# A change to a kernel

A Trainium2 kernel in Tile. Each change is traced through the code before it is run; then its result is given, and at the end why.

## The inputs

From the reference program:

~~~python
D_MODEL = 1024
BATCH = 1
SEQ = 1024
DEPTH = 1
MEM_LEN = 256
D_MIX = D_MODEL
D_SGU = D_MIX // 2
SGU_HEADS = 4
SGU_HEAD_DIM = D_SGU // SGU_HEADS
CHUNK = 128
D_RWKV = D_MIX - D_SGU
RWKV_HEAD_DIM = 64
RWKV_HEADS = D_RWKV // RWKV_HEAD_DIM
DECAY_LORA = 64
ICL_LORA = 64
C_SGU = 3 * D_SGU
C_RWKV = 4 * D_RWKV + DECAY_LORA + ICL_LORA
C_IN = C_SGU + C_RWKV
XATTN_HEADS = 4
XATTN_HEAD_DIM = D_MODEL // XATTN_HEADS
RMS_EPS = 1e-6
LN_EPS = 1e-5
GN_EPS = 64e-5
kernel_name = 'hybrid_sgu_rwkv7_memxattn'
_first_inputs = setup_inputs
~~~

The reference program's inputs, by name, type and shape:

~~~text
x: float32 [1, 1024, 1024]
mem: float32 [1, 256, 1024]
ln_mix_g: float32 [1, 1024]
w_in: float32 [1, 1024, 3712]
sgu_ln_g: float32 [1, 512]
sgu_ln_b: float32 [1, 512]
sgu_ws: float32 [1, 4, 128, 128]
sgu_bs: float32 [1, 4, 128]
sgu_out_g: float32 [1, 512]
rw_mu: float32 [1, 2176]
rw_w0: float32 [1, 512]
rw_w2: float32 [1, 64, 512]
rw_a0: float32 [1, 512]
rw_a2: float32 [1, 64, 512]
rw_k_k: float32 [1, 512]
rw_k_a: float32 [1, 512]
rw_r_k: float32 [1, 8, 64]
rw_gn_g: float32 [1, 512]
rw_gn_b: float32 [1, 512]
w_out: float32 [1, 1024, 1024]
ln_x_g: float32 [1, 1024]
ln_mem_g: float32 [1, 1024]
w_q: float32 [1, 1024, 1024]
w_kv: float32 [1, 1024, 2048]
w_o: float32 [1, 1024, 1024]
ln_f_g: float32 [1024]
~~~

## The kernel

This version passes the check below. Parts that the changes do not touch are left out, as marked.

~~~python
from contextlib import ExitStack
import math
import concourse.bass as bass
import concourse.tile as tile
from concourse import mybir
from concourse._compat import with_exitstack
F32 = mybir.dt.float32
F32R = mybir.dt.float32r
AF = mybir.ActivationFunctionType
ALU = mybir.AluOpType
AX = mybir.AxisListType
PSUM = bass.MemoryType.PSUM
DRAM = bass.MemoryType.DRAM
P = 128
T = 1024
KT = 8
HT = 512
C = 64
NC = HT // C
NPAIR = 4
LOGA = math.exp(-0.5)
SHIFT = 19.4
CST = {}
_o = 0
for _n, _w in (("ident", 128), ("blk", 128), ("blk2", 2), ("mask_r", 64), ("mask_a", 64),
               ("m16", 64), ("m32", 64), ("causal", 128), ("ones", 128),
               ("id16", 256), ("rmask", 512)):
    CST[_n] = (_o, _w)
    _o += _w
CST_W = _o
CST_1 = CST["id16"][0]
VEC = {}
_o = 0
for _n, _w in (("ln_mix", 8), ("mu", 17), ("w0", 4), ("a0", 4), ("k_k", 4), ("k_a", 4), ("r_k", 4),
               ("gn_g", 4), ("gn_b", 4), ("s_lng", 4), ("s_lnb", 4), ("s_og", 4), ("ln_x", 8), ("ln_mem", 8)):
    VEC[_n] = (_o, _w)
    _o += _w
VEC_W = _o
@with_exitstack
def tile_hybrid_block(ctx: ExitStack, tc: tile.TileContext, x, xT, memT, cst_d, vec_d, w_sv, w_blk, w2_d, a2_d,
                      wsT_d, bs_d, w_out_d, w_qT_d, w_kv_d, w_o_d, lnf_d, out):
# ... lines 42 to 48 stand in the diff
    psC = ctx.enter_context(tc.tile_pool(name="psC", bufs=1, space=PSUM))
    dram = ctx.enter_context(tc.tile_pool(name="dram", bufs=1, space=DRAM))
    def mm_ps():
        return psA.tile([P, 512], F32, name="mm")
    def co_ps():
        return psB.tile([P, 512], F32, name="co")
    def cb_ps():
        return psB.tile([P, 512], F32, name="cb")
    def ce_ps():
# ... lines 58 to 64 stand in the diff
        return cst[:, o:o + w]
    def vc(n, i):
        o, _ = VEC[n]
        return vec[:, o + i:o + i + 1]
    def vcs(n):
        o, w = VEC[n]
        return vec[:, o:o + w]
    ident = cs_("ident")
    ones = cs_("ones")
    mhalf = const.tile([P, 16], F32, name="mhalf")
    nc.gpsimd.memset(mhalf, -0.5)
    shiftp = const.tile([P, 2], F32, name="shiftp")
    nc.gpsimd.memset(shiftp[:, 0:1], SHIFT)
    nc.gpsimd.memset(shiftp[:, 1:2], -SHIFT)
    der = const.tile([P, 17 + 7 * 4], F32, name="der")
    d_mu = der[:, 0:17]
    d_w0, d_a0, d_ka, d_1ka, d_gg, d_gb, d_og = [der[:, 17 + 4 * i:21 + 4 * i] for i in range(7)]
    nc.vector.tensor_scalar(out=d_mu, in0=vcs("mu"), scalar1=-1.0, scalar2=1.0, op0=ALU.mult, op1=ALU.add)
# ... lines 83 to 88 stand in the diff
        n = src.shape[-1] if len(src.shape) == 2 else None
        t = pool.tile([P, 16], F32, name="rs_t")[:, 0:n]
        nc.vector.tensor_scalar(out=t, in0=src, scalar1=scale, scalar2=eps, op0=ALU.mult, op1=ALU.add)
        nc.gpsimd.tensor_tensor(out=dst, in0=t, in1=mhalf[:, 0:n], op=ALU.pow)
# ... lines 93 to 131 stand in the diff
    ml = mk_p.tile([P, KT, 256], F32R, name="ml")
    mbc = mk_p.tile([P, 256], F32, name="mbc")
    def kv_block(b, halves):
        ps = mm_ps()
        for g, (hi, lo) in enumerate(halves):
            for k in range(4):
                kk = 4 * g + k
                mm3(ps[:, 0:256], hi[:, k, :], lo[:, k, :], mh[:, kk, :], ml[:, kk, :], kk == 0, kk == 7)
        kv = mk_p.tile([P, 256], F32, name="kv", bufs=2)
# ... lines 141 to 177 stand in the diff
            ps = mm_ps()
            ts = slice(h * HT, (h + 1) * HT)
# ... lines 180 to 200 stand in the diff
            mv = sg_p.tile([P, 2], F32, name="bmv", bufs=2)
            nc.vector.bn_stats(out=st, in_=vg)
            nc.vector.bn_aggr(out=mv, in_=st)
            rs = sg_p.tile([P, 1], F32, name="brs", bufs=2)
            rsqrt_small(rs, mv[:, 1:2], 1.0, 1e-5, sg_p)
            nc.vector.tensor_scalar(out=vn[:, i, :], in0=vg, scalar1=mv[:, 0:1], scalar2=rs,
                                    op0=ALU.subtract, op1=ALU.mult)
        wsm = sg_p.tile([P, 4, P], F32, name="wsm")
        nc.sync.dma_start(out=wsm, in_=wsT_d)
        nc.vector.tensor_tensor(out=wsm, in0=wsm, in1=cs_("causal").unsqueeze(1).broadcast_to([P, 4, P]), op=ALU.mult)
        bsb = sg_p.tile([P, 4, P], F32, name="bsb")
        nc.sync.dma_start(out=bsb, in_=bs_d.unsqueeze(0).broadcast_to([P, 4, P]))
        w1 = co_ps()
        nc.tensor.matmul(w1, ones, wsm.rearrange("p h t -> p (h t)"), start=True, stop=True)
# ... lines 215 to 221 stand in the diff
            sg = sg_p.tile([P, T], F32, name="sg", bufs=2)
            def u_evac(h, ps, ut=ut):
                nc.scalar.activation(out=ut[:, h * HT:(h + 1) * HT], in_=ps, func=AF.Gelu)
            def g_evac(h, ps, sg=sg):
                th = sg_p.tile([P, HT], F32, name="gth", bufs=2)
                nc.scalar.activation(out=th, in_=ps, func=AF.Tanh, scale=0.5)
                nc.vector.scalar_tensor_tensor(out=sg[:, h * HT:(h + 1) * HT], in0=th, scalar=1.0, in1=ps,
                                               op0=ALU.add, op1=ALU.mult)
            z_block(j, u_evac)
            z_block(4 + j, g_evac)
            for h in range(2):
                ts = slice(h * HT, (h + 1) * HT)
                sv = co_ps()
                for c in range(4):
                    nc.tensor.matmul(sv[:, c * P:(c + 1) * P], vn[:, 4 * h + c, j * P:(j + 1) * P], wsm[:, j, :],
                                     start=True, stop=True)
                qq = q[:, j, ts]
                nc.vector.scalar_tensor_tensor(out=qq.rearrange("p (c t) -> p c t", c=4),
                                               in0=sv.rearrange("p (c t) -> p c t", c=4), scalar=vc("s_lng", j),
                                               in1=bsb[:, j, :].unsqueeze(1).broadcast_to([P, 4, P]),
                                               op0=ALU.mult, op1=ALU.add)
                nc.vector.tensor_tensor(out=qq, in0=qq, in1=ut[:, ts], op=ALU.mult)
                if j == 0:
                    nc.scalar.activation(out=acc[:, ts], in_=qq, func=AF.Square)
                else:
                    sq = sg_p.tile([P, HT], F32, name="ssq", bufs=2)
                    nc.scalar.activation(out=sq, in_=qq, func=AF.Square)
# ... lines 249 to 261 stand in the diff
    with tc.tile_pool(name="rw", bufs=1) as rw:
        cst2 = rw.tile([P, CST_W - CST_1], F32, name="cst2")
        nc.sync.dma_start(out=cst2, in_=cst_d[:, CST_1:CST_W])
        id16 = cst2[0:64, 0:256].rearrange("p (a b) -> p a b", a=16)
        rmask = cst2[:, 256:768]
        st_t = [rw.tile([P, P], F32, name=f"state{i}") for i in range(2)]
        for t in st_t:
            nc.gpsimd.memset(t, 0.0)
        nt_scr = [dram.tile([2, NC, C + 1, C], F32, name=f"nt_scr{i}") for i in range(2)]
        t_img = [dram.tile([2, NC, C + 1, C], F32, name=f"t_img{i}") for i in range(2)]
        zero = rw.tile([P, 520], F32, name="zero", tag="E")
        nc.gpsimd.memset(zero, 0.0)
        for d in t_img:
            nc.sync.dma_start(out=bass.AP(tensor=d.tensor, offset=d.offset, ap=[[520, P], [1, 520]]), in_=zero)
# ... lines 276 to 279 left out
        for i, wd in enumerate((w2_d, a2_d)):
            raw = rw.tile([P, 512], F32, name="lraw", tag="th1")
            nc.sync.dma_start(out=raw[0:64], in_=wd)
            nc.sync.dma_start(out=raw[64:128], in_=wd)
            nc.scalar.copy(out=whi[i], in_=raw)
            rows = slice(64 * i, 64 * i + 64)
            nc.vector.tensor_tensor(out=wlo[rows], in0=raw[rows], in1=whi[i][rows].bitcast(F32), op=ALU.subtract)
        carry = {}
        def shift_evac(b, h, ps, dst):
            t1 = rw.tile([P, HT + 1], F32, name="t1")
# ... lines 290 to 293 left out
            nc.scalar.activation(out=t1[:, 1:HT + 1], in_=ps, func=AF.Copy, scale=vc("mu", b))
            if h == 0:
                carry[b] = rw.tile([P, 1], F32, name="carry", bufs=2)
                nc.gpsimd.tensor_copy(out=carry[b], in_=t1[:, HT:HT + 1])
            nc.vector.scalar_tensor_tensor(out=dst, in0=ps, scalar=d_mu[:, b:b + 1], in1=t1[:, 0:HT],
                                           op0=ALU.mult, op1=ALU.add)
        zwa = rw.tile([P, T], F32, name="zwa", tag="bkt")
        z_block(8, lambda h, ps: shift_evac(0, h, ps, zwa[:, h * HT:(h + 1) * HT]))
        lstk = []
        for i in range(2):
            f = rw.tile([64, T], F32, name="lf", tag="avt", bufs=2)
            stk = rw.tile([P, T], F32R, name=f"lstk{i}")
            if i == 0:
                nc.scalar.activation(out=f, in_=zwa[0:64], func=AF.Tanh)
            else:
                nc.scalar.copy(out=f, in_=zwa[64:128])
            rh, rl = slice(64 * i, 64 * i + 64), slice(64 - 64 * i, 128 - 64 * i)
            nc.scalar.copy(out=stk[rh], in_=f)
            if i == 0:
                nc.vector.tensor_tensor(out=stk[rl], in0=f, in1=stk[rh].bitcast(F32), op=ALU.subtract)
            else:
                nc.vector.tensor_tensor(out=stk[rl], in0=zwa[64:128], in1=stk[rh].bitcast(F32), op=ALU.subtract)
            lstk.append(stk)
        state = {"i": 0}
        c3 = lambda t: t.rearrange("p (c t) -> p c t", c=NC)
        def elementwise(p, h, u):
            r, k, v = u["r"], u["k"], u["v"]
            ts = slice(h * HT, (h + 1) * HT)
            pc = slice(p * P, (p + 1) * P)
            th = []
            for i in range(2):
                ps = ce_ps()
                rows = slice(64 * i, 64 * i + 64)
                nc.tensor.matmul(ps, whi[i][:, pc], lstk[i][:, ts], start=True, stop=False)
                nc.tensor.matmul(ps, wlo[rows, pc], lstk[i][rows, ts], start=False, stop=True)
                t = rw.tile([P, HT], F32, name=f"th{i}")
                nc.scalar.activation(out=t, in_=ps, func=AF.Tanh, scale=0.5, bias=(d_w0, d_a0)[i][:, p:p + 1])
                th.append(t)
            thw, tha = th
            nc.vector.tensor_scalar(out=thw, in0=thw, scalar1=0.5, scalar2=0.5, op0=ALU.mult, op1=ALU.add)
            cs = rw.tile([P, HT], F32, name="cs")
            nc.vector.tensor_tensor_scan(out=cs, data0=rmask, data1=thw, initial=0.0, op0=ALU.mult, op1=ALU.add)
            E = rw.tile([P, NC, C + 1], F32, name="E")
            nc.gpsimd.memset(E[:, :, 0:1], math.exp(SHIFT))
            nc.scalar.activation(out=E[:, :, 1:C + 1], in_=c3(cs), func=AF.Exp, scale=-LOGA, bias=shiftp[:, 0:1])
            dc = rw.tile([P, NC], F32, name="dc", bufs=2)
            nc.scalar.activation(out=dc, in_=cs[:, C - 1::C], func=AF.Exp, scale=-LOGA)
            nc.scalar.activation(out=cs, in_=cs, func=AF.Exp, scale=LOGA, bias=shiftp[:, 1:2])
            ei = c3(cs)
            kk = rw.tile([P, HT], F32, name="kk")
            nc.scalar.activation(out=kk, in_=k, func=AF.Copy, scale=vc("k_k", p))
            sq = thw
            nc.scalar.activation(out=sq, in_=kk, func=AF.Square)
            n2 = ce_ps()
            for i in range(4):
                nc.tensor.matmul(n2[:, 2 * i:2 * i + 2], sq[:, i * P:(i + 1) * P], cs_("blk2"), start=True, stop=True)
            dn = rw.tile([P, 8], F32, name="dn")
            nc.vector.tensor_scalar(out=dn, in0=n2[:, 0:8], scalar1=1e-24, scalar2=-2.0, op0=ALU.max, op1=ALU.mult)
            nc.vector.reciprocal(out=dn, in_=dn)
            db = sq
# ... lines 354 to 360 stand in the diff
            nc.vector.tensor_tensor(out=arv[:, :, 1, :], in0=c3(kk), in1=E[:, :, 0:C], op=ALU.mult)
            nc.vector.scalar_tensor_tensor(out=kk, in0=tha, scalar=1.0, in1=kk, op0=ALU.add, op1=ALU.mult)
            nc.vector.tensor_tensor(out=kk, in0=kk, in1=cs, op=ALU.mult)
            bk = rw.tile([P, NC, 2, C], F32, name="bk")
            nc.vector.tensor_tensor(out=bk[:, :, 0, :], in0=c3(kk), in1=c3(dps), op=ALU.mult)
            nc.vector.tensor_scalar(out=tha, in0=tha, scalar1=d_ka[:, p:p + 1], scalar2=d_1ka[:, p:p + 1],
                                    op0=ALU.mult, op1=ALU.add)
            nc.vector.tensor_tensor(out=k, in0=k, in1=tha, op=ALU.mult)
            nc.vector.tensor_tensor(out=bk[:, :, 1, :], in0=c3(k), in1=ei, op=ALU.mult)
# ... lines 370 to 376 stand in the diff
            arv, bk = u["arv"], u["bk"]
            gr = rw.tile([P, NC, 2, C], F32, name="gr", bufs=2)
            an = rw.tile([P, NC, C], F32, name="an", bufs=2)
            nt1 = rw.tile([P, NC, C], F32, name="nt1", bufs=2)
            ak1 = rw.tile([P, NC, C], F32, name="ak1", bufs=2)
            m_r = cs_("mask_r").unsqueeze(1).broadcast_to([P, 4, C])
            m_a = cs_("mask_a").unsqueeze(1).broadcast_to([P, 4, C])
            for hh in (1, 0):
                for g4 in range(2):
                    sl = slice(4 * g4, 4 * g4 + 4)
                    ps = co_ps().rearrange("p (c x t) -> p c x t", c=4, x=2)
                    for c in range(4):
                        cc = 4 * g4 + c
                        nc.tensor.matmul(ps[:, c, :, :], bk[R[hh], cc, :, :], arv[R[hh], cc, 0:2, :],
# ... lines 391 to 400 left out
            X = rw.tile([64, 16, 16], F32, name="X")
            ns, ti = nt_scr[u["n"] % 2], t_img[u["n"] % 2]
            for hh in (1, 0):
                nc.sync.dma_start(out=ns[hh, :, 0:C, :].rearrange("c s t -> s c t"), in_=ntl[hh][R[hh]])
            nc.sync.dma_start(out=L, in_=diag(ns))
            nc.vector.tensor_tensor(out=X, in0=L.rearrange("p s t -> p t s"), in1=id16, op=ALU.add)
            for s in range(1, 15):
                m = 15 - s
                tmp = rw.tile([64, 56], F32, name="xtmp", bufs=2)[:, 0:m * s].rearrange("p (a b) -> p a b", a=m)
                nc.vector.tensor_tensor(out=tmp, in0=L[:, s, s + 1:16].unsqueeze(2).broadcast_to([64, m, s]),
                                        in1=X[:, s, 0:s].unsqueeze(1).broadcast_to([64, m, s]), op=ALU.mult)
                nc.vector.tensor_tensor(out=X[:, s + 1:16, 0:s], in0=X[:, s + 1:16, 0:s], in1=tmp, op=ALU.add)
            nc.sync.dma_start(out=diag(ti), in_=X)
# ... lines 414 to 419 left out
            for g4 in range(2):
                sl = slice(4 * g4, 4 * g4 + 4)
                ps = co_ps().rearrange("p (c x) -> p c x", c=4)
                for c in range(4):
                    nc.tensor.transpose(out=ps[:, c, :], in_=arv[:, 4 * g4 + c, 1:3, :], identity=ident)
                nc.scalar.copy(out=avt[:, sl, :], in_=ps)
                nc.scalar.copy(out=a1[64:128, sl, :], in_=ps[0:64, :, 64:128])
                ps = co_ps().rearrange("p (c x) -> p c x", c=4)
                for c in range(4):
                    nc.tensor.transpose(out=ps[:, c, :], in_=bk[:, 4 * g4 + c, :, :], identity=ident)
                nc.scalar.copy(out=bkt[:, sl, :], in_=ps)
            u.update(gr=gr, avt=avt, bkt=bkt, a1=a1, t16=t16, ntl=ntl, akl=akl)
        def solve(p, h, u):
            avt, a1, t16, ntl, akl = (u[n] for n in ("avt", "a1", "t16", "ntl", "akl"))
            def pair_mm(fl, fr):
                ps = cb_ps().rearrange("p (c t) -> p c t", c=NC)
# ... lines 436 to 441 left out
            nc.scalar.copy(out=akv, in_=ps)
# ... lines 443 to 447 left out
            mk = lambda m: cs_(m).unsqueeze(1).broadcast_to([P, NC, C])
# ... lines 449 to 451 left out
            nc.vector.tensor_tensor(out=t32, in0=t16, in1=ps, op=ALU.add)
# ... lines 453 to 456 left out
            nc.vector.tensor_tensor(out=tt, in0=tt, in1=ps, op=ALU.add)
# ... lines 458 to 460 left out
            nc.scalar.copy(out=at, in_=ps)
            ps = pair_mm(lambda hh, c: tt[R[hh], c, :], lambda hh, c: akv[R[hh], c, :])
            for hh in range(2):
                nc.scalar.copy(out=avt[0:64, :, 64 * hh:64 * hh + 64], in_=ps[R[hh]])
            u.update(at=at)
        def serial(p, h, u):
            arv, gr, avt, bkt, at, dc = (u[n] for n in ("arv", "gr", "avt", "bkt", "at", "dc"))
            ytok = rw.tile([P, 4, P], F32, name="ytok")
            yps = None
            for c in range(NC):
# ... lines 471 to 474 left out
                us = psC.tile([P, 512], F32, name="us")
                if not first:
                    if not last:
                        sd = rw.tile([P, P], F32, name="sd", bufs=2)
                        nc.scalar.activation(out=sd, in_=s_old, func=AF.Copy, scale=dc[:, c:c + 1])
                    nc.tensor.matmul(us[0:64, 0:P], at[:, c, :], s_old, start=True, stop=True)
                    nc.vector.tensor_tensor(out=avt[0:64, c, :], in0=avt[0:64, c, :], in1=us[0:64, 0:P], op=ALU.add)
                if not last:
                    for hh in range(2):
                        sp = us[R[hh], P:P + 64]
                        nc.tensor.matmul(sp, bkt[:, c, R[hh]], avt[:, c, R[hh]], start=True, stop=True)
                    for hh in range(2):
                        sp = us[R[hh], P:P + 64]
# ... lines 488 to 490 left out
                        else:
                            nc.vector.scalar_tensor_tensor(out=s_new[R[hh], R[hh]], in0=sp, scalar=dc[R[hh], c:c + 1],
                                                           in1=sd[R[hh], R[hh]], op0=ALU.mult, op1=ALU.add)
                if c % 2 == 0:
                    yps = psC.tile([P, 512], F32, name="yps")
                yr = yps[64 * (c % 2):64 * (c % 2) + 64]
                if not first:
                    nc.tensor.matmul(yr[:, 0:P], arv[:, c, 0, :], s_old, start=True, stop=False, skip_group_check=True)
                for hh in range(2):
                    nc.tensor.matmul(yr[:, R[hh]], gr[:, c, hh, :], avt[:, c, R[hh]],
                                     start=first, stop=True, skip_group_check=True)
                if c % 2 == 1:
                    nc.scalar.copy(out=ytok[:, c // 2, :], in_=yps[:, 0:P])
                state["i"] += 1
            return ytok
        def finish(p, h, u, ytok):
            ts = slice(h * HT, (h + 1) * HT)
            y8 = ytok.rearrange("p i (h v) -> p (i h) v", h=2)
            sm = rw.tile([P, 8], F32, name="gsm")
            nc.vector.tensor_reduce(out=sm, in_=y8, axis=AX.X, op=ALU.add)
            nc.vector.scalar_tensor_tensor(out=y8, in0=sm.unsqueeze(2).broadcast_to([P, 8, C]), scalar=-1.0 / C, in1=y8,
                                           op0=ALU.mult, op1=ALU.add)
            ysq = rw.tile([P, 8, C], F32, name="ysq")
            nc.scalar.activation(out=ysq, in_=y8, func=AF.Square)
            sv = rw.tile([P, 8], F32, name="gsv")
            nc.vector.tensor_reduce(out=sv, in_=ysq, axis=AX.X, op=ALU.add)
            rs = rw.tile([P, 8], F32, name="grs")
            rsqrt_small(rs, sv, 1.0 / C, 64e-5, rw)
            nc.vector.tensor_tensor(out=y8, in0=y8, in1=rs.unsqueeze(2).broadcast_to([P, 8, C]), op=ALU.mult)
            ps = psC.tile([P, 512], F32, name="yps")
            for i in range(4):
                nc.tensor.transpose(out=ps[:, i * P:(i + 1) * P], in_=ytok[:, i, :], identity=ident)
            yc = ysq.rearrange("p a b -> p (a b)")
            nc.scalar.activation(out=yc, in_=ps, func=AF.Identity, scale=d_gg[:, p:p + 1], bias=d_gb[:, p:p + 1])
            nc.vector.tensor_tensor(out=yc, in0=yc, in1=u["r"], op=ALU.add)
            nc.vector.tensor_tensor(out=yc, in0=yc, in1=u["g"], op=ALU.mult)
            nc.sync.dma_start(out=y_scr[4 + p][:, ts], in_=yc)
        def gate(h, ps_dst):
            th = rw.tile([P, HT], F32, name="gth", tag="t1")
            nc.scalar.activation(out=th, in_=ps_dst, func=AF.Tanh, scale=0.5)
            nc.vector.scalar_tensor_tensor(out=ps_dst, in0=th, scalar=1.0, in1=ps_dst, op0=ALU.add, op1=ALU.mult)
        for p in range(NPAIR):
            us = []
            rkb = rw.tile([P, P], F32, name="rkb", bufs=2)
            nc.vector.tensor_scalar(out=rkb, in0=cs_("blk"), scalar1=vc("r_k", p), scalar2=0.5,
                                    op0=ALU.mult, op1=ALU.mult)
            for h in range(2):
# ... lines 538 to 544 stand in the diff
            batch(p, 0, us[0])
            solve(p, 0, us[0])
            y0 = serial(p, 0, us[0])
            def evg(h, ps):
                us[h]["g"] = rw.tile([P, HT], F32, name="zg", bufs=2)
                shift_evac(4 + 4 * p, h, ps, us[h]["g"])
                gate(h, us[h]["g"])
            z_block(12 + 4 * p, evg)
            finish(p, 0, us[0], y0)
            elementwise(p, 1, us[1])
            batch(p, 1, us[1])
# ... lines 556 to 595 stand in the diff
                ktl = kpp.tile([P, 4, 256], F32R, name="ktl", bufs=1)
                ktr = kpp.tile([P, 4, 256], F32, name="ktr")
# ... lines 598 to 604 stand in the diff
                            kk = 2 * hh + k
# ... lines 606 to 614 stand in the diff
                nc.sync.dma_start(out=vtr, in_=kv_scr[8 + 2 * hd:10 + 2 * hd].rearrange("b p m -> p b m"))
                vth = vpp.tile([P, 2, 256], F32R, name="vth")
                vtl = vpp.tile([P, 2, 256], F32R, name="vtl")
                split(vth, vtl, vtr)
                for nh in range(2):
# ... lines 620 to 631 stand in the diff
                            ms = slice(mt * P, mt * P + P)
                            mm3(ps, vth[:, k, ms], vtl[:, k, ms], whl[k][0], whl[k][1], k == 0, k == 1)
                        split(vp_h[:, 2 * hd + mt, ns], vp_l[:, 2 * hd + mt, ns], ps)
        with tc.tile_pool(name="at", bufs=2) as ap_:
            lnf = ap_.tile([P, T], F32, name="lnf", bufs=1)
            nc.sync.dma_start(out=lnf, in_=lnf_d.broadcast_to([P, T]))
            def row_rstd(src, junk, name):
                ss = ap_.tile([P, 1], F32, name=name + "s", bufs=2)
                nc.scalar.activation(out=junk, in_=src, func=AF.Square, accum_out=ss)
                rs = ap_.tile([P, 1], F32, name=name + "r", bufs=2)
                rsqrt_small(rs, ss, 1.0 / 1024, 1e-6, ap_)
                return rs
            def transpose_split(src, pool, nh, nl):
                res = []
                for g in range(2):
                    ps = (co_ps, cb_ps)[g]()
# ... lines 648 to 655 stand in the diff
            def scores(i):
                hv = h_all[:, i, :]
                pr = ap_.tile([P, T], F32, name="pr", bufs=2)
                rs = row_rstd(hv, pr, "h")
                sc = ap_.tile([P, 1], F32, name="sc", bufs=2)
                nc.vector.tensor_scalar(out=sc, in0=rs, scalar1=1.0 / 16, scalar2=None, op0=ALU.mult)
                hT = transpose_split(hv, wp, "w_hi", "w_lo")
                mx = ap_.tile([P, 4], F32, name="mx", bufs=2)
                sm = ap_.tile([P, 4], F32, name="sm", bufs=2)
                for nb in range(2):
# ... lines 666 to 672 stand in the diff
                    for hh in range(2):
                        hd = 2 * nb + hh
                        nc.scalar.activation(out=pr[:, 256 * hd:256 * hd + 256], in_=ps[:, 256 * hh:256 * hh + 256],
                                             func=AF.Exp, scale=sc, bias=mx[:, hd:hd + 1], accum_out=sm[:, hd:hd + 1])
                nc.vector.reciprocal(out=sm, in_=sm)
                pr3 = pr.rearrange("p (h m) -> p h m", h=4)
                nc.vector.tensor_tensor(out=pr3, in0=pr3, in1=sm.unsqueeze(2).broadcast_to([P, 4, 256]), op=ALU.mult)
                return pr
            def attend(i, pr):
                hv = h_all[:, i, :]
                pT = transpose_split(pr, ap_, "p_hi", "p_lo")
                for nb in range(2):
                    ns = slice(nb * 512, nb * 512 + 512)
                    ps = mm_ps()
                    for k in range(KT):
                        mm3(ps, pT[k][0], pT[k][1], vp_h[:, k, ns], vp_l[:, k, ns], k == 0, k == 7)
                    nc.vector.tensor_tensor(out=hv[:, ns], in0=hv[:, ns], in1=ps, op=ALU.add)
                o = ap_.tile([P, T], F32, name="o", bufs=1)
                rs2 = row_rstd(hv, o, "f")
                nc.vector.scalar_tensor_tensor(out=o, in0=hv, scalar=rs2, in1=lnf, op0=ALU.mult, op1=ALU.mult)
# ... lines 693 to 698 left out
def _consts():
# ... lines 700 to 706 left out
    put("ident", np.eye(P))
# ... lines 708 to 717 left out
    put("ones", 1.0)
    return c
def kernel(**inputs):
# ... lines 721 to 726 left out
    def kmaj(w):
        return cont(w.reshape(-1, P, w.shape[1]).transpose(1, 0, 2))
    def blocks(w):
        n = w.shape[1] // P
# ... lines 731 to 737 left out
    for p in range(4):
        for w in range(4):
            blk.append(col(z0 + 512 * w + P * p))
            mus.append(mu[512 * w + P * p:512 * w + P * p + P])
    w_blk = cont(np.stack([b.reshape(KT, P, P).transpose(1, 0, 2) for b in blk]))
# ... lines 743 to 746 left out
    for n, k in (("ln_mix", "ln_mix_g"), ("w0", "rw_w0"), ("a0", "rw_a0"), ("k_k", "rw_k_k"), ("k_a", "rw_k_a"),
                 ("r_k", "rw_r_k"), ("gn_g", "rw_gn_g"), ("gn_b", "rw_gn_b"), ("s_lng", "sgu_ln_g"),
                 ("s_lnb", "sgu_ln_b"), ("s_og", "sgu_out_g"), ("ln_x", "ln_x_g"), ("ln_mem", "ln_mem_g")):
        put(n, a[k][0].reshape(-1, P).T)
    put("mu", np.stack(mus).T)
    ins = {
        "x": cont(x),
        "xT": kmaj(x.T),
        "memT": kmaj(a["mem"][0].T),
        "cst": _consts(),
        "vec": vec,
        "w_sv": kmaj(w_in[:, 512:1024]),
# ... lines 759 to 764 left out
        "w_qT": blocks(cont(a["w_q"][0].T)),
# ... lines 766 to 771 left out
    for n, v in ins.items():
        arrays[f"in_{n}"] = v
        args.append(nc.dram_tensor(f"in_{n}", v.shape, mybir.dt.from_np(v.dtype), kind="ExternalInput").ap())
    args.append(nc.dram_tensor("out_0", (T, T), F32, kind="ExternalOutput").ap())
# ... lines 776 to 778 left out
    return r.results[0]["out_0"].reshape(1, T, T)
~~~

## The check

Each version is built for the chip and then run in the instruction-level simulator with its race detector on. The run must end, and the outputs must be finite and agree with the reference within bounds. A version can fail by a data race, a semaphore race, a deadlock, NaN or inf, wrong values, a read of memory that it has not written, or a refusal by the build. The simulator fills memory that was never written with NaN and refuses most reads of bytes that still belong to an earlier tile. Tile gives a tile its slot at its first write; tiles of one tag take their slots in the order in which the code first writes them, while other ready work may be reordered; a deadlock over slots is found when the kernel is built.

## Change 1, to the kernel above

~~~diff
--- before.py
+++ after.py
@@ -42,7 +42,7 @@
     nc = tc.nc
     const = ctx.enter_context(tc.tile_pool(name="const", bufs=1))
     big = ctx.enter_context(tc.tile_pool(name="big", bufs=1))
-    wp = ctx.enter_context(tc.tile_pool(name="wp", bufs=3))
+    wp = ctx.enter_context(tc.tile_pool(name="wp", bufs=1))
     psA = ctx.enter_context(tc.tile_pool(name="psA", bufs=3, space=PSUM))
     psB = ctx.enter_context(tc.tile_pool(name="psB", bufs=1, space=PSUM))
     psD = ctx.enter_context(tc.tile_pool(name="psD", bufs=1, space=PSUM))
@@ -58,7 +58,6 @@
         return psD.tile([P, 512], F32, name="ce")
     cst = const.tile([P, CST_1], F32, name="cst")
     vec = const.tile([P, VEC_W], F32, name="vec")
-    nc.sync.dma_start(out=cst, in_=cst_d[:, 0:CST_1])
     nc.sync.dma_start(out=vec, in_=vec_d)
     def cs_(n):
         o, w = CST[n]
@@ -83,6 +82,7 @@
     for dst, src in ((d_w0, "w0"), (d_a0, "a0"), (d_ka, "k_a"), (d_gg, "gn_g"), (d_gb, "gn_b"), (d_og, "s_og")):
         nc.vector.tensor_scalar(out=dst, in0=vcs(src), scalar1=0.5, scalar2=None, op0=ALU.mult)
     nc.vector.tensor_scalar(out=d_1ka, in0=d_ka, scalar1=-1.0, scalar2=1.0, op0=ALU.mult, op1=ALU.add)
+    s_r = const.tile([P, 8], F32, name="s_r")
     y_scr = dram.tile([KT, P, T], F32, name="y_scr")
     kv_scr = dram.tile([16, P, 256], F32, name="kv_scr")
     def rsqrt_small(dst, src, scale, eps, pool):
@@ -93,39 +93,34 @@
     def split(dst_hi, dst_lo, src):
         nc.scalar.copy(out=dst_hi, in_=src)
         nc.vector.tensor_tensor(out=dst_lo, in0=src, in1=dst_hi.bitcast(F32), op=ALU.subtract)
-    def load_blk8(src, pool, eng=None):
-        raw = pool.tile([P, KT, P], F32, name="b_raw", bufs=3)
-        nc.sync.dma_start(out=raw, in_=src)
-        hi = pool.tile([P, KT, P], F32R, name="b_hi", bufs=2)
-        lo = pool.tile([P, KT, P], F32R, name="b_lo", bufs=2)
-        split(hi, lo, raw)
-        return [(hi[:, 4 * g:4 * g + 4, :], lo[:, 4 * g:4 * g + 4, :]) for g in range(2)]
-    def load_half(src):
-        raw = wp.tile([P, 4, P], F32, name="w_raw", bufs=2)
-        nc.sync.dma_start(out=raw, in_=src)
-        hi = wp.tile([P, 4, P], F32R, name="w_hi")
-        lo = wp.tile([P, 4, P], F32R, name="w_lo")
-        split(hi, lo, raw)
+    def split_ip(hi, lo, eng=None):
+        nc.scalar.copy(out=hi, in_=lo.bitcast(F32))
+        (eng or nc.gpsimd).tensor_tensor(out=lo, in0=lo.bitcast(F32), in1=hi.bitcast(F32), op=ALU.subtract)
+    def fetch(src, shape):
+        lo = wp.tile(shape, F32R, name="w_lo", bufs=5)
+        nc.sync.dma_start(out=lo, in_=src.bitcast(F32R))
+        return lo
+    def finish_split(lo, shape, eng=None):
+        hi = wp.tile(shape, F32R, name="w_hi", bufs=4)
+        split_ip(hi, lo, eng)
         return hi, lo
-    def load_blk(src):
-        return [load_half(src[:, 4 * g:4 * g + 4, :]) for g in range(2)]
+    def load_split(src, shape, eng=None):
+        return finish_split(fetch(src, shape), shape, eng)
+    def load_blk(src, eng=None):
+        return [load_split(src[:, 4 * g:4 * g + 4, :], [P, 4, P], eng) for g in range(2)]
     def mm3(ps, lh, ll, rh, rl, first, last):
         nc.tensor.matmul(ps, lh, rh, start=first, stop=False)
         nc.tensor.matmul(ps, lh, rl, start=False, stop=False)
         nc.tensor.matmul(ps, ll, rh, start=False, stop=last)
-    def bcast_stat(acc, n, scale, eps, pool, ps_list):
-        st = co_ps()
+    def col_rstd(r, st, n, scale, eps, pool):
+        rsqrt_small(r, st[:, 0:2 * n:2], scale, eps, pool)
+    def bcast_cols(r, n, ps, pool):
+        bc = pool.tile([P, 4, P], F32, name="st_bc")
+        nc.scalar.copy(out=bc[:, 0:n, :], in_=r.unsqueeze(2).broadcast_to([P, n, P]))
         for i in range(n):
-            nc.tensor.matmul(st[:, 2 * i:2 * i + 2], acc[:, i * P:(i + 1) * P], ones[:, 0:2], start=True, stop=True)
-        r = pool.tile([P, 8], F32, name="st_r")
-        rsqrt_small(r[:, 0:n], st[:, 0:2 * n:2], scale, eps, pool)
-        bc = pool.tile([P, 8, P], F32, name="st_bc")
-        nc.scalar.copy(out=bc[:, 0:n, :], in_=r[:, 0:n].unsqueeze(2).broadcast_to([P, n, P]))
-        for i in range(n):
-            nc.tensor.matmul(ps_list[i // 4][:, (i % 4) * P:(i % 4 + 1) * P], bc[:, i, :], ident,
-                             start=True, stop=True)
+            nc.tensor.transpose(out=ps[:, i * P:(i + 1) * P], in_=bc[:, i, :], identity=ident)
     xh = big.tile([P, KT, T], F32R, name="xh", tag="big0")
-    xl = big.tile([P, KT, T], F32R, name="xl", tag="big1")
+    xl = [big.tile([P, 4, T], F32R, name=f"xl{g}", tag=f"big1{g}") for g in range(2)]
     mkv = ctx.enter_context(ExitStack())
     mk_p = mkv.enter_context(tc.tile_pool(name="mkv", bufs=1))
     mh = mk_p.tile([P, KT, 256], F32R, name="mh")
@@ -141,37 +136,56 @@
         nc.vector.tensor_tensor(out=kv, in0=ps[:, 0:256], in1=mbc, op=ALU.mult)
         nc.sync.dma_start(out=kv_scr[b], in_=kv)
     with tc.tile_pool(name="pre", bufs=1) as pre:
-        xr = pre.tile([P, KT, T], F32, name="xr")
+        for g in range(2):
+            nc.sync.dma_start(out=ml[:, 4 * g:4 * g + 4, :], in_=memT[:, 4 * g:4 * g + 4, :].bitcast(F32R))
+        nc.sync.dma_start(out=cst, in_=cst_d[:, 0:CST_1])
+        kv0 = [fetch(w_kv_d[0][:, 4 * g:4 * g + 4, :], [P, 4, P]) for g in range(2)]
+        xr = [pre.tile([P, KT, HT], F32, name=f"xr{h}") for h in range(2)]
+        for h in range(2):
+            for k2 in range(4):
+                nc.sync.dma_start(out=xr[h][:, 2 * k2:2 * k2 + 2, :], in_=xT[:, 2 * k2:2 * k2 + 2, h * HT:(h + 1) * HT])
+        msq = pre.tile([P, KT, 256], F32, name="msq")
+        for g in range(2):
+            nc.scalar.activation(out=msq[:, 4 * g:4 * g + 4, :], in_=ml[:, 4 * g:4 * g + 4, :].bitcast(F32), func=AF.Square)
         for k in range(KT):
-            nc.sync.dma_start(out=xr[:, k, :], in_=xT[:, k, :])
-        mraw = pre.tile([P, KT, 256], F32, name="mraw")
-        nc.sync.dma_start(out=mraw, in_=memT)
-        xacc = pre.tile([P, T], F32, name="xacc")
-        for k in range(KT):
-            dst = xacc if k == 0 else pre.tile([P, T], F32, name="xsq", bufs=2)
-            nc.scalar.activation(out=dst, in_=xr[:, k, :], func=AF.Square)
-            if k:
-                nc.vector.tensor_tensor(out=xacc, in0=xacc, in1=dst, op=ALU.add)
-        xb = [cb_ps(), ce_ps()]
-        bcast_stat(xacc, 8, 1.0 / 1024, 1e-6, pre, xb)
+            mlf = ml[:, k, :].bitcast(F32)
+            nc.scalar.activation(out=mh[:, k, :], in_=mlf, func=AF.Copy, scale=vc("ln_mem", k))
+            nc.vector.scalar_tensor_tensor(out=ml[:, k, :], in0=mlf, scalar=vc("ln_mem", k),
+                                           in1=mh[:, k, :].bitcast(F32), op0=ALU.mult, op1=ALU.subtract)
+        for n in (4, 2, 1):
+            nc.gpsimd.tensor_tensor(out=msq[:, 0:n, :], in0=msq[:, 0:n, :], in1=msq[:, n:2 * n, :], op=ALU.add)
+        mst = co_ps()
+        for i in range(2):
+            nc.tensor.matmul(mst[:, 2 * i:2 * i + 2], msq[:, 0, i * P:(i + 1) * P], ones[:, 0:2], start=True, stop=True)
+        mr = pre.tile([P, 2], F32, name="mr")
+        col_rstd(mr, mst, 2, 1.0 / 1024, 1e-6, pre)
+        mbp = cb_ps()
+        bcast_cols(mr, 2, mbp, pre)
+        nc.scalar.copy(out=mbc, in_=mbp[:, 0:256])
+        kv_block(0, [finish_split(lo, [P, 4, P]) for lo in kv0])
         for h in range(2):
             ts = slice(h * HT, (h + 1) * HT)
+            acc = pre.tile([P, 2, HT], F32, name="xacc")
+            for k2 in range(4):
+                sq = acc if k2 == 0 else pre.tile([P, 2, HT], F32, name="xsq", bufs=2)
+                nc.scalar.activation(out=sq, in_=xr[h][:, 2 * k2:2 * k2 + 2, :], func=AF.Square)
+                if k2:
+                    nc.vector.tensor_tensor(out=acc, in0=acc, in1=sq, op=ALU.add)
+            nc.vector.tensor_tensor(out=acc[:, 0, :], in0=acc[:, 0, :], in1=acc[:, 1, :], op=ALU.add)
+            st = co_ps()
+            for i in range(4):
+                nc.tensor.matmul(st[:, 2 * i:2 * i + 2], acc[:, 0, i * P:(i + 1) * P], ones[:, 0:2], start=True, stop=True)
+            xs = pre.tile([P, 4], F32, name="xs")
+            col_rstd(xs, st, 4, 1.0 / 1024, 1e-6, pre)
+            xb = ce_ps()
+            bcast_cols(xs, 4, xb, pre)
             for k in range(KT):
-                nc.vector.scalar_tensor_tensor(out=xr[:, k, ts], in0=xr[:, k, ts], scalar=vc("ln_mix", k), in1=xb[h],
+                xv = xr[h][:, k, :]
+                nc.vector.scalar_tensor_tensor(out=xv, in0=xv, scalar=vc("ln_mix", k), in1=xb,
                                                op0=ALU.mult, op1=ALU.mult)
-                split(xh[:, k, ts], xl[:, k, ts], xr[:, k, ts])
-        for k in range(KT):
-            nc.scalar.activation(out=mh[:, k, :], in_=mraw[:, k, :], func=AF.Copy, scale=vc("ln_mem", k))
-            nc.vector.scalar_tensor_tensor(out=ml[:, k, :], in0=mraw[:, k, :], scalar=vc("ln_mem", k),
-                                           in1=mh[:, k, :].bitcast(F32), op0=ALU.mult, op1=ALU.subtract)
-        macc = pre.tile([P, 256], F32, name="macc")
-        nc.scalar.activation(out=mraw, in_=mraw, func=AF.Square)
-        nc.vector.tensor_reduce(out=macc, in_=mraw.rearrange("p k m -> p m k"), axis=AX.X, op=ALU.add)
-        mbp = cb_ps()
-        bcast_stat(macc, 2, 1.0 / 1024, 1e-6, pre, [mbp])
-        nc.scalar.copy(out=mbc, in_=mbp[:, 0:256])
-        for b in range(8):
-            kv_block(b, load_blk8(w_kv_d[b], pre))
+                split(xh[:, k, ts], xl[k // 4][:, k % 4, ts], xv)
+            for b in ((1, 2, 3, 4), (5, 6, 7))[h]:
+                kv_block(b, load_blk(w_kv_d[b]))
     def z_block(b, evac):
         halves = load_blk(w_blk[b])
         for h in range(2):
@@ -180,21 +194,20 @@
             for g, (hi, lo) in enumerate(halves):
                 for k in range(4):
                     kk = 4 * g + k
-                    mm3(ps, hi[:, k, :], lo[:, k, :], xh[:, kk, ts], xl[:, kk, ts], kk == 0, kk == 7)
+                    mm3(ps, hi[:, k, :], lo[:, k, :], xh[:, kk, ts], xl[kk // 4][:, kk % 4, ts], kk == 0, kk == 7)
             evac(h, ps)
     with tc.tile_pool(name="sgu", bufs=1) as sg_p:
         vh = sg_p.tile([P, KT, 512], F32R, name="vh")
         vl = sg_p.tile([P, KT, 512], F32R, name="vl")
         for k in range(KT):
-            raw = wp.tile([P, 512], F32, name="w_raw", bufs=2)
-            nc.sync.dma_start(out=raw, in_=w_sv[:, k, :])
-            split(vh[:, k, :], vl[:, k, :], raw)
+            nc.sync.dma_start(out=vl[:, k, :], in_=w_sv[:, k, :].bitcast(F32R))
+            split_ip(vh[:, k, :], vl[:, k, :])
         vn = sg_p.tile([P, 8, 512], F32, name="vn")
         for i in range(8):
             ps = mm_ps()
             ts = slice(i * P, (i + 1) * P)
             for k in range(KT):
-                mm3(ps, xh[:, k, ts], xl[:, k, ts], vh[:, k, :], vl[:, k, :], k == 0, k == 7)
+                mm3(ps, xh[:, k, ts], xl[k // 4][:, k % 4, ts], vh[:, k, :], vl[:, k, :], k == 0, k == 7)
             vg = sg_p.tile([P, 512], F32, name="vg", bufs=2)
             nc.scalar.activation(out=vg, in_=ps, func=AF.Gelu)
             st = sg_p.tile([P, 6], F32, name="bst", bufs=2)
@@ -215,7 +228,7 @@
         for j in range(4):
             nc.vector.scalar_tensor_tensor(out=bsb[:, j, :], in0=w1[:, j * P:(j + 1) * P], scalar=vc("s_lnb", j),
                                            in1=bsb[:, j, :], op0=ALU.mult, op1=ALU.add)
-        q = sg_p.tile([P, 4, T], F32, name="q")
+        q = sg_p.tile([P, 4, T], F32, name="q", tag="vh")
         acc = sg_p.tile([P, T], F32, name="acc")
         for j in range(4):
             ut = sg_p.tile([P, T], F32, name="ut", bufs=2)
@@ -249,13 +262,11 @@
                     nc.vector.tensor_tensor(out=acc[:, ts], in0=acc[:, ts], in1=sq, op=ALU.add)
                 nc.vector.scalar_tensor_tensor(out=qq, in0=qq, scalar=d_og[:, j:j + 1], in1=sg[:, ts],
                                                op0=ALU.mult, op1=ALU.mult)
-        sb = [cb_ps(), ce_ps()]
-        bcast_stat(acc, 8, 1.0 / 512, 1e-6, sg_p, sb)
-        for j in range(4):
-            for h in range(2):
-                ts = slice(h * HT, (h + 1) * HT)
-                nc.vector.tensor_tensor(out=q[:, j, ts], in0=q[:, j, ts], in1=sb[h], op=ALU.mult)
             nc.sync.dma_start(out=y_scr[j], in_=q[:, j, :])
+        st = co_ps()
+        for i in range(8):
+            nc.tensor.matmul(st[:, 2 * i:2 * i + 2], acc[:, i * P:(i + 1) * P], ones[:, 0:2], start=True, stop=True)
+        col_rstd(s_r, st, 8, 1.0 / 512, 1e-6, sg_p)
         for b in range(8, 16):
             kv_block(b, load_blk(w_kv_d[b]))
     mkv.close()
@@ -354,7 +365,7 @@
             nc.scalar.copy(out=db.rearrange("p (i c) -> p i c", i=8), in_=dn.unsqueeze(2).broadcast_to([P, 8, 64]))
             dps = ce_ps()
             for i in range(4):
-                nc.tensor.matmul(dps[:, i * P:(i + 1) * P], db[:, i * P:(i + 1) * P], ident, start=True, stop=True)
+                nc.tensor.transpose(out=dps[:, i * P:(i + 1) * P], in_=db[:, i * P:(i + 1) * P], identity=ident)
             arv = rw.tile([P, NC, 3, C], F32, name="arv", bufs=2)
             nc.scalar.copy(out=arv[:, :, 2, :], in_=c3(v))
             nc.vector.tensor_tensor(out=arv[:, :, 0, :], in0=c3(r), in1=E[:, :, 1:C + 1], op=ALU.mult)
@@ -370,7 +381,7 @@
             nc.vector.tensor_tensor(out=k, in0=r, in1=k, op=ALU.mult)
             bo = ce_ps()
             nc.tensor.matmul(bo, u["rkb"], k, start=True, stop=True)
-            nc.vector.tensor_tensor(out=r, in0=bo, in1=v, op=ALU.mult)
+            nc.vector.tensor_tensor(out=c3(r), in0=c3(bo), in1=arv[:, :, 2, :], op=ALU.mult)
             u.update(bk=bk, dc=dc, arv=arv)
         R = (slice(0, 64), slice(64, 128))
         def batch(p, h, u):
@@ -538,7 +549,7 @@
                 us.append(dict(rkb=rkb, n=2 * p + h))
             for w, n in enumerate("rkv"):
                 def ev(h, ps, w=w, n=n):
-                    us[h][n] = rw.tile([P, HT], F32, name="z" + n, bufs=dict(r=4, k=2, v=3)[n])
+                    us[h][n] = rw.tile([P, HT], F32, name="z" + n, bufs=dict(r=4, k=2, v=2)[n])
                     shift_evac(1 + 4 * p + w, h, ps, us[h][n])
                 z_block(9 + 4 * p + w, ev)
             elementwise(p, 0, us[0])
@@ -556,40 +567,34 @@
             solve(p, 1, us[1])
             finish(p, 1, us[1], serial(p, 1, us[1]))
         h_all = big.tile([P, 8, T], F32, name="h_all", tag="big0")
-        def w_out_half(g):
-            wo = big.tile([P, 2, 4, T], F32R, name="wo", tag="big1")
+        def out_proj(g):
             for nh in range(2):
                 ns = slice(nh * 512, nh * 512 + 512)
+                wo = big.tile([P, 2, 4, 512], F32R, name="wo", tag=f"big1{nh}")
                 for k in range(4):
-                    raw = wp.tile([P, 512], F32, name="w_raw", bufs=2)
-                    nc.sync.dma_start(out=raw, in_=w_out_d[:, 4 * g + k, ns])
-                    split(wo[:, 0, k, ns], wo[:, 1, k, ns], raw)
-            return wo
-        def out_proj(g, wo):
-            for i in range(8):
-                ts = slice(i * P, (i + 1) * P)
-                hv = h_all[:, i, :]
-                yr = wp.tile([P, 4, P], F32, name="w_raw", bufs=2)
-                nc.sync.dma_start(out=yr, in_=y_scr[4 * g:4 * g + 4, :, ts].rearrange("k p t -> p k t"))
-                if g == 0:
-                    nc.sync.dma_start(out=hv, in_=x[ts, :])
-                yh = wp.tile([P, 4, P], F32R, name="w_hi")
-                yl = wp.tile([P, 4, P], F32R, name="w_lo")
-                split(yh, yl, yr)
-                for nh in range(2):
-                    ns = slice(nh * 512, nh * 512 + 512)
+                    nc.sync.dma_start(out=wo[:, 1, k, :], in_=w_out_d[:, 4 * g + k, ns].bitcast(F32R))
+                    split_ip(wo[:, 0, k, :], wo[:, 1, k, :])
+                for i in range(8):
+                    ts = slice(i * P, (i + 1) * P)
+                    hv = h_all[:, i, ns]
+                    if g == 0:
+                        nc.sync.dma_start(out=hv, in_=x[ts, ns])
+                    yh, yl = load_split(y_scr[4 * g:4 * g + 4, :, ts].rearrange("k p t -> p k t"), [P, 4, P])
                     ps = mm_ps()
                     for k in range(4):
-                        mm3(ps, yh[:, k, :], yl[:, k, :], wo[:, 0, k, ns], wo[:, 1, k, ns], k == 0, k == 3)
-                    nc.vector.tensor_tensor(out=hv[:, ns], in0=hv[:, ns], in1=ps, op=ALU.add)
-        out_proj(0, w_out_half(0))
-        wo_b = w_out_half(1)
-        out_proj(1, wo_b)
+                        mm3(ps, yh[:, k, :], yl[:, k, :], wo[:, 0, k, :], wo[:, 1, k, :], k == 0, k == 3)
+                    if g == 0:
+                        nc.vector.scalar_tensor_tensor(out=hv, in0=ps, scalar=s_r[:, i:i + 1], in1=hv,
+                                                       op0=ALU.mult, op1=ALU.add)
+                    else:
+                        nc.vector.tensor_tensor(out=hv, in0=hv, in1=ps, op=ALU.add)
+        out_proj(0)
+        out_proj(1)
     with tc.tile_pool(name="tail", bufs=1) as tl:
         kp_l = tl.tile([P, KT, T], F32R, name="kp_l")
         vp_h = tl.tile([P, KT, T], F32R, name="vp_h")
         vp_l = tl.tile([P, KT, T], F32R, name="vp_l")
-        kp_h = big.tile([P, KT, T], F32R, name="kp_h", tag="big1")
+        kp_h = [big.tile([P, KT, 512], F32R, name=f"kp_h{g}", tag=f"big1{g}") for g in range(2)]
         with tc.tile_pool(name="kp", bufs=2) as kpp:
             for hp in range(2):
                 kth = kpp.tile([P, 4, 256], F32R, name="kth", bufs=1)
@@ -598,7 +603,7 @@
                 nc.sync.dma_start(out=ktr, in_=kv_scr[4 * hp:4 * hp + 4].rearrange("b p m -> p b m"))
                 split(kth, ktl, ktr)
                 for dt in range(KT):
-                    hi, lo = load_half(w_qT_d[dt][:, 4 * hp:4 * hp + 4, :])
+                    hi, lo = load_split(w_qT_d[dt][:, 4 * hp:4 * hp + 4, :], [P, 4, P])
                     ps = mm_ps()
                     for hh in range(2):
                         for k in range(2):
@@ -606,9 +611,9 @@
                             mm3(ps[:, 256 * hh:256 * hh + 256], hi[:, kk, :], lo[:, kk, :], kth[:, kk, :], ktl[:, kk, :],
                                 k == 0, k == 1)
                     ds = slice(512 * hp, 512 * hp + 512)
-                    nc.scalar.activation(out=kp_h[:, dt, ds], in_=ps, func=AF.Copy, scale=vc("ln_x", dt))
+                    nc.scalar.activation(out=kp_h[hp][:, dt, :], in_=ps, func=AF.Copy, scale=vc("ln_x", dt))
                     nc.vector.scalar_tensor_tensor(out=kp_l[:, dt, ds], in0=ps, scalar=vc("ln_x", dt),
-                                                   in1=kp_h[:, dt, ds].bitcast(F32), op0=ALU.mult, op1=ALU.subtract)
+                                                   in1=kp_h[hp][:, dt, :].bitcast(F32), op0=ALU.mult, op1=ALU.subtract)
         with tc.tile_pool(name="vp", bufs=2) as vpp:
             for hd in range(4):
                 vtr = vpp.tile([P, 2, 256], F32, name="vtr", bufs=1)
@@ -620,12 +625,7 @@
                     ns = slice(nh * 512, nh * 512 + 512)
                     whl = []
                     for k in range(2):
-                        raw = wp.tile([P, 512], F32, name="w_raw", bufs=2)
-                        nc.sync.dma_start(out=raw, in_=w_o_d[:, 2 * hd + k, ns])
-                        hi = wp.tile([P, 512], F32R, name="w_hi")
-                        lo = wp.tile([P, 512], F32R, name="w_lo")
-                        split(hi, lo, raw)
-                        whl.append((hi, lo))
+                        whl.append(load_split(w_o_d[:, 2 * hd + k, ns], [P, 512]))
                     for mt in range(2):
                         ps = mm_ps()
                         for k in range(2):
@@ -648,8 +648,8 @@
                     for k in range(4):
                         nc.tensor.transpose(out=ps[:, k * P:(k + 1) * P], in_=src[:, (4 * g + k) * P:(4 * g + k + 1) * P],
                                             identity=ident)
-                    hi = pool.tile([P, 512], F32R, name=nh)
-                    lo = pool.tile([P, 512], F32R, name=nl)
+                    hi = pool.tile([P, 512], F32R, name=nh, bufs=4 if pool is wp else 2)
+                    lo = pool.tile([P, 512], F32R, name=nl, bufs=5 if pool is wp else 2)
                     split(hi, lo, ps)
                     res += [(hi[:, k * P:(k + 1) * P], lo[:, k * P:(k + 1) * P]) for k in range(4)]
                 return res
@@ -666,7 +666,7 @@
                     ns = slice(nb * 512, nb * 512 + 512)
                     ps = mm_ps()
                     for k in range(KT):
-                        mm3(ps, hT[k][0], hT[k][1], kp_h[:, k, ns], kp_l[:, k, ns], k == 0, k == 7)
+                        mm3(ps, hT[k][0], hT[k][1], kp_h[nb][:, k, :], kp_l[:, k, ns], k == 0, k == 7)
                     m2 = mx[:, 2 * nb:2 * nb + 2]
                     nc.vector.tensor_reduce(out=m2, in_=ps.rearrange("p (h m) -> p h m", h=2), axis=AX.X, op=ALU.max)
                     nc.vector.tensor_scalar(out=m2, in0=m2, scalar1=sc, scalar2=-1.0, op0=ALU.mult, op1=ALU.mult)
~~~

### Trace

1. The diff, hunk by hunk:
- `wp` goes to `bufs=1` with explicit counts: `w_lo` 5, `w_hi` 4, and no `w_raw`.
- The `cst` load moves into the `pre` block.
- `s_r` [128,8] is added to `const`.
- `split_ip`, `fetch`, `finish_split` and `load_split` replace the raw-tile loaders. `col_rstd` and `bcast_cols` replace `bcast_stat`.
- `xl` becomes two tiles under tags `big10` and `big11`.
- `pre` is rewritten: `ml` is loaded directly, `xr` has two halves, and `msq`, `mr`, `xs`, `xacc` and `xsq` are used with banks `co`, `cb` and `ce`.
- `vl` is loaded directly. `q` takes tag `vh`. The SGU norm is deferred through `s_r`.
- `dps` uses transpose. `r` is formed from `arv[:, :, 2, :]`, and `zv` has 2 slots.
- `out_proj` loops over `nh` first. `wo` and `kp_h` use tags `big10` and `big11`.
- `w_qT_d` and `w_o_d` go through `load_split`, and `transpose_split` gets explicit counts.

2. Is `cst` read before its load? The early derived vectors read only `vcs(...)`, which is `vec`, and `d_ka`, which is formed from it. `ones` and `ident` are views made without access. The first read is the `mst` matmul with `ones[:, 0:2]`, after `nc.sync.dma_start(out=cst, ...)`. That load closes the question.

3. Can `split_ip` lose the original value? `lo` receives the fp32 bits, `hi` is a rounded copy, and `lo` becomes `lo - hi` in place. Tile orders the scalar read before the GpSimd write and the write before `mm3`. Both GpSimd operands are in SBUF with equal shapes, and each output element replaces the element just read. The arithmetic holds if the DMA preserves the bits.

4. Does that DMA cast? The line is `nc.sync.dma_start(out=lo, in_=src.bitcast(F32R))`, with both sides declared F32R. The Trainium skill's DMA page reserves casting for GpSimd issue. It adds that a float32r source is read as float32, so a float32r destination counts as a cast. Applied to this line, that would be a refusal of a sync-issued DMA. The bitcast gives equal declared types and equal widths, which asks for a byte copy. The printed lines contain no builder check that settles it. This stays the largest open risk, and it applies equally to `ml`, `vl`, `wo` and `fetch`.

5. Memory-side values. The square into `msq` reads `ml` before its overwrite, an order Tile tracks. `mh` is the scaled and rounded value, and `ml` becomes `mlf*scale - mh`. The sum runs with n=4 (slices 0..3 plus 4..7), n=2 (0..1 plus 2..3), then n=1 (0 plus 1). All eight slices are summed into slice 0. `mr` has shape [128,2] and `st[:, 0:4:2]` has two columns. `mbc` is written before `kv_block(0, ...)`.

6. x-side values. For h=0, `k2=0` writes `acc` and `k2=1,2,3` add pairs. Then slice 1 is added to slice 0, so eight channel blocks are covered. `xs` has four columns and `st[:, 0:8:2]` has four. The transposes fill 4×128 columns, one 2 KiB bank. The trip k=5 writes `xl[1][:, 1, ts]`, and h=1 ends with k=7 in `xl[1][:, 3, ts]`. `z_block` and the `vn` matmuls read the same index pair.

7. Is replacing `matmul(bc, ident)` with transpose equivalent? Both give `bc.T`. Source, identity and output are all F32, and the tile is 128×128. The four slices of one bank accumulate nothing, so clearing the written bits between them is harmless. The same holds for `dps`, whose input is `db`.

8. Slots of `wp`. `kv0` holds two `w_lo` tiles, and `finish_split` adds two `w_hi` tiles. The next block's two `w_lo` tiles bring the total to four of five, and the fifth waits only on the first block's matmuls. `z_block` holds 2+2 tiles. Each `out_proj` trip holds 1+1. `w_o_d` trips hold 2+2, and so does each `scores` call. No held set exceeds the counts, and no holder needs a later tile of the same tag to finish. The question of a slot cycle closes.

9. `q` under tag `vh`: `vh` is 8·512·4 = 16384 bytes and `q` is 4·1024·4 = 16384. The last printed read of `vh` is the i=7 matmul of the `vn` loop. The first write of `q` is for j=0, which follows and waits for the release. `vl` has its own tag.

10. Deferred norm: `y_scr[j]` is now stored inside the j loop after both h trips, before any rstd. `acc` sums the squares taken before `d_og`. The matmul of `acc` slice i with ones puts token i·128+p on partition p, so `s_r[:, i:i+1]` matches row tile i. In `out_proj(0)`, `ps*s_r + hv` scales only the SGU half, and `out_proj(1)` adds the RWKV half unscaled. A token factor commutes with the channel contraction, so the result agrees.

11. `zv` with two slots: for h=0 the last printed read of `v` is now the copy into `arv[:, :, 2, :]`. The `bo` product reads that copy, which is exact F32. `arv` has two slots and lives until `serial`. For p=1 the first `zv` needs the slot of p=0, h=0, long released. The second needs that of h=1, released in `elementwise(0, 1)`. `finish` reads `r` and `g` only. The left-out lines of `batch` start from `arv, bk`. The suspicion closes on `in1=arv[:, :, 2, :]`.

12. Tags `big10` and `big11`: an `xl` half is 4·1024·4 = 16384, `wo` is 2·4·512·4 = 16384, and `kp_h[g]` is 8·512·4 = 16384. The order on each tag is `xl`, `wo` (g=0), `wo` (g=1), `kp_h`. Each predecessor has finished its reads in code order. `h_all` reuses `xh` after the final `z_block`. The x load for (i, nh) writes exactly the half that is then added, and both halves are loaded during g=0. `kp_h[nb][:, k, :]` matches the `hp` half written.

13. Space in the tail:
- `big` is 65536 and `tl` is 98304.
- `wp` is 9·2048 = 18432, against 16384 before.
- `ap_` has `lnf` 4096, `pr` 8192, `p_hi` and `p_lo` 8192, `o` 4096, and small tiles about 576, in all 25152.
- `const` is 3104+352+64+32+192+32 = 3776.

The sum is 211200, against about 208 KiB. The visible tiles leave about 1,600 bytes. Lines 693 to 698 are left out, so a further tile there cannot be counted. In `rw`, `wp` grows by 2048, `zv` shrinks by 2048, and `s_r` adds 32. `pre` and `sgu` both shrink.

14. PSUM: `mst` and `st` share the single `co` bank in sequence. `mbp` uses `cb` and `xb` uses `ce`. Each is read before its next tile is first written, and Tile supplies the release waits. GpSimd sees no PSUM operand: `rsqrt_small` reads PSUM on Vector and gives GpSimd the SBUF tile `t`.

15. Weighing: dataflow, slot counts, tags and values all close. The riskiest new access is the sync DMA into F32R tiles, where the skill's cast remark points toward a refusal. Against it stands `in_=src.bitcast(F32R)`, which makes the declared types equal and the transfer a plain copy. No race, deadlock or wrong value follows from the printed lines. The forecast is a pass, with a build refusal as the main alternative.

Verdict before the run: it passes the check (chance of passing: 66 in 100).

### Result

The version was refused by the build.

~~~text
ValueError: only gpsimd can initiate dmas that cast (dtypes that differ, or float32r to float32r), but attempted to cast in_=AP(tensor=DRamTensorHandle(name='in_memT', shape=VecI64([128, 8, 256]), dtype=dt.float32r, base_partition=0, manual_sbuf_range=None, manual_base_name=None, donated_from=None), offset=0, ap=[[2048, 128], [256, 4], [1, 256]], const_val=None, runtime_checks=(), dep_tracking_offset=None) to out=AP(tensor=Tile(name='ml_105', shape=VecI64([128, 8, 256]), dtype=dt.float32r, base_partition=0, manual_sbuf_range=None, manual_base_name=None, donated_from=None), offset=0, ap=[[2048, 128], [256, 4], [1, 256]], const_val=None, runtime_checks=(), dep_tracking_offset=None)
  line 777, in kernel: tile_hybrid_block(tc, *args)
  line 140, in tile_hybrid_block: nc.sync.dma_start(out=ml[:, 4 * g:4 * g + 4, :], in_=memT[:, 4 * g:4 * g + 4, :].bitcast(F32R))
~~~

## Why change 1 failed

Another version passed the same check. Against the failing version (the hunks that bear on the fault; 4 others are left out):

~~~diff
--- before.py
+++ after.py
@@ -90,22 +92,20 @@
         t = pool.tile([P, 16], F32, name="rs_t")[:, 0:n]
         nc.vector.tensor_scalar(out=t, in0=src, scalar1=scale, scalar2=eps, op0=ALU.mult, op1=ALU.add)
         nc.gpsimd.tensor_tensor(out=dst, in0=t, in1=mhalf[:, 0:n], op=ALU.pow)
-    def split(dst_hi, dst_lo, src):
-        nc.scalar.copy(out=dst_hi, in_=src)
-        nc.vector.tensor_tensor(out=dst_lo, in0=src, in1=dst_hi.bitcast(F32), op=ALU.subtract)
-    def split_ip(hi, lo, eng=None):
-        nc.scalar.copy(out=hi, in_=lo.bitcast(F32))
-        (eng or nc.gpsimd).tensor_tensor(out=lo, in0=lo.bitcast(F32), in1=hi.bitcast(F32), op=ALU.subtract)
+    def split(hi, lo, src, eng=None):
+        nc.scalar.copy(out=hi, in_=src)
+        (eng or nc.gpsimd).tensor_tensor(out=lo, in0=src, in1=hi.bitcast(F32), op=ALU.subtract)
     def fetch(src, shape):
-        lo = wp.tile(shape, F32R, name="w_lo", bufs=5)
-        nc.sync.dma_start(out=lo, in_=src.bitcast(F32R))
-        return lo
-    def finish_split(lo, shape, eng=None):
-        hi = wp.tile(shape, F32R, name="w_hi", bufs=4)
-        split_ip(hi, lo, eng)
+        raw = wp.tile(shape, F32, name="w_raw", bufs=W_RAW)
+        nc.sync.dma_start(out=raw, in_=src)
+        return raw
+    def halves(raw, shape, eng=None):
+        hi = wp.tile(shape, F32R, name="w_hi", bufs=W_HL)
+        lo = wp.tile(shape, F32R, name="w_lo", bufs=W_HL)
+        split(hi, lo, raw, eng)
         return hi, lo
     def load_split(src, shape, eng=None):
-        return finish_split(fetch(src, shape), shape, eng)
+        return halves(fetch(src, shape), shape, eng)
     def load_blk(src, eng=None):
         return [load_split(src[:, 4 * g:4 * g + 4, :], [P, 4, P], eng) for g in range(2)]
     def mm3(ps, lh, ll, rh, rl, first, last):
@@ -136,8 +136,9 @@
         nc.vector.tensor_tensor(out=kv, in0=ps[:, 0:256], in1=mbc, op=ALU.mult)
         nc.sync.dma_start(out=kv_scr[b], in_=kv)
     with tc.tile_pool(name="pre", bufs=1) as pre:
+        mraw = pre.tile([P, KT, 256], F32, name="mraw")
         for g in range(2):
-            nc.sync.dma_start(out=ml[:, 4 * g:4 * g + 4, :], in_=memT[:, 4 * g:4 * g + 4, :].bitcast(F32R))
+            nc.sync.dma_start(out=mraw[:, 4 * g:4 * g + 4, :], in_=memT[:, 4 * g:4 * g + 4, :])
         nc.sync.dma_start(out=cst, in_=cst_d[:, 0:CST_1])
         kv0 = [fetch(w_kv_d[0][:, 4 * g:4 * g + 4, :], [P, 4, P]) for g in range(2)]
         xr = [pre.tile([P, KT, HT], F32, name=f"xr{h}") for h in range(2)]
@@ -146,11 +147,10 @@
                 nc.sync.dma_start(out=xr[h][:, 2 * k2:2 * k2 + 2, :], in_=xT[:, 2 * k2:2 * k2 + 2, h * HT:(h + 1) * HT])
         msq = pre.tile([P, KT, 256], F32, name="msq")
         for g in range(2):
-            nc.scalar.activation(out=msq[:, 4 * g:4 * g + 4, :], in_=ml[:, 4 * g:4 * g + 4, :].bitcast(F32), func=AF.Square)
+            nc.scalar.activation(out=msq[:, 4 * g:4 * g + 4, :], in_=mraw[:, 4 * g:4 * g + 4, :], func=AF.Square)
         for k in range(KT):
-            mlf = ml[:, k, :].bitcast(F32)
-            nc.scalar.activation(out=mh[:, k, :], in_=mlf, func=AF.Copy, scale=vc("ln_mem", k))
-            nc.vector.scalar_tensor_tensor(out=ml[:, k, :], in0=mlf, scalar=vc("ln_mem", k),
+            nc.scalar.activation(out=mh[:, k, :], in_=mraw[:, k, :], func=AF.Copy, scale=vc("ln_mem", k))
+            nc.vector.scalar_tensor_tensor(out=ml[:, k, :], in0=mraw[:, k, :], scalar=vc("ln_mem", k),
                                            in1=mh[:, k, :].bitcast(F32), op0=ALU.mult, op1=ALU.subtract)
         for n in (4, 2, 1):
             nc.gpsimd.tensor_tensor(out=msq[:, 0:n, :], in0=msq[:, 0:n, :], in1=msq[:, n:2 * n, :], op=ALU.add)
@@ -162,7 +162,7 @@
         mbp = cb_ps()
         bcast_cols(mr, 2, mbp, pre)
         nc.scalar.copy(out=mbc, in_=mbp[:, 0:256])
-        kv_block(0, [finish_split(lo, [P, 4, P]) for lo in kv0])
+        kv_block(0, [halves(w, [P, 4, P]) for w in kv0])
         for h in range(2):
             ts = slice(h * HT, (h + 1) * HT)
             acc = pre.tile([P, 2, HT], F32, name="xacc")
@@ -200,8 +200,7 @@
         vh = sg_p.tile([P, KT, 512], F32R, name="vh")
         vl = sg_p.tile([P, KT, 512], F32R, name="vl")
         for k in range(KT):
-            nc.sync.dma_start(out=vl[:, k, :], in_=w_sv[:, k, :].bitcast(F32R))
-            split_ip(vh[:, k, :], vl[:, k, :])
+            split(vh[:, k, :], vl[:, k, :], fetch(w_sv[:, k, :], [P, 512]))
         vn = sg_p.tile([P, 8, 512], F32, name="vn")
         for i in range(8):
             ps = mm_ps()
@@ -572,8 +571,7 @@
                 ns = slice(nh * 512, nh * 512 + 512)
                 wo = big.tile([P, 2, 4, 512], F32R, name="wo", tag=f"big1{nh}")
                 for k in range(4):
-                    nc.sync.dma_start(out=wo[:, 1, k, :], in_=w_out_d[:, 4 * g + k, ns].bitcast(F32R))
-                    split_ip(wo[:, 0, k, :], wo[:, 1, k, :])
+                    split(wo[:, 0, k, :], wo[:, 1, k, :], fetch(w_out_d[:, 4 * g + k, ns], [P, 512]))
                 for i in range(8):
                     ts = slice(i * P, (i + 1) * P)
                     hv = h_all[:, i, ns]
~~~

The refused line is `nc.sync.dma_start(out=ml[:, 4 * g:4 * g + 4, :], in_=memT[:, 4 * g:4 * g + 4, :].bitcast(F32R))`. The source is declared float32r by the bitcast and `ml` is an F32R tile. The message states the deciding rule: only gpsimd may start a DMA that casts, and float32r to float32r counts as a cast. The Trainium skill's DMA page agrees: casting is tied to GpSimd issue, enforced at build time, and a float32r source is read as float32, so a float32r destination always casts. Equal declared types therefore do not make a plain copy.

The `ml` load is the first such DMA in build order, at g=0. The same form stands in `fetch`, in the `vl` load and in the `wo` load. Those would break the same rule, but the build stopped before them (not run).

The passing version loads into F32 tiles, `mraw` and the `w_raw` tiles of `fetch`, with F32 sources. The float32r tiles are then written by compute alone: the `mh` activation, the `ml` subtraction, and `split`, which writes `hi` and `lo`. This cures the fault, since no sync DMA in the changed lines has a float32r side any more. The original kernel was protected the same way by `mraw`, `b_raw` and `w_raw`.

On a chip. The build refuses this version, so no program exists and nothing reaches a chip.

The trace in hindsight. Step 4 is the wrong step. It raised the right question and recalled that a float32r destination counts as a cast, then said "The bitcast gives equal declared types and equal widths, which asks for a byte copy" and that no printed check settles it. That assumed a cast needs differing types. The rule it had just cited names the float32r-to-float32r case and calls the engine restriction enforced at build time, so `nc.sync` with `out=lo` of F32R was enough for a refusal. The original's F32 `w_raw`, `b_raw` and `mraw` showed the legal form. Step 15 then used the same equality to outweigh the rule.

Step 8 has a small slip: with four of five `w_lo` slots held, the fifth tile takes the free slot, and it is the sixth that waits for the first block's matmuls. Its conclusion is unaffected. The byte total of step 13 recounts to 211200. The trace named no second fault.

To carry over. When a change loads float32r tiles directly by DMA, check the issuing engine: a float32r destination is a cast even from a float32r-bitcast source, and only GpSimd may issue it. On sync, load into an F32 tile and let a compute instruction write the float32r one.
